# A change to a kernel

A Trainium2 kernel in Tile. Each change is traced through the code before it is run; then its result is given, and at the end why.

## The inputs

From the reference program:

~~~python
D_MODEL = 1024
BATCH = 1
SEQ = 256
DEPTH = 1
CHUNK = 64
Q_BLOCK = 128
ATT_WIDTH = D_MODEL // 2
ATT_HEAD_DIM = 64
ATT_HEADS = ATT_WIDTH // (2 * ATT_HEAD_DIM)
LRU_WIDTH = D_MODEL - ATT_WIDTH
LRU_BLOCKS = 8
LRU_BLOCK_DIM = LRU_WIDTH // LRU_BLOCKS
LRU_C = 8.0
CONV_WIDTH = 4
IN_COLS = 3 * ATT_WIDTH + 2 * LRU_WIDTH
N_EXPERTS = 32
TOP_K = 4
D_EXPERT = D_MODEL
SWIGLU_LIMIT = 7.0
SWIGLU_ALPHA = 1.702
EXPERT_BLOCK = 256
ALPHA = (2.0 * DEPTH) ** 0.25
BETA = (8.0 * DEPTH) ** -0.25
LN_EPS = 1e-5
SUBLN_EPS = 1e-5
kernel_name = "hybrid_diffattn_rglru_moe_deepnorm"
~~~

## The kernel

This version passes the check below. Parts that the changes do not touch are left out, as marked.

~~~python
import math
from contextlib import ExitStack
import concourse.bass as bass
import concourse.tile as tile
from concourse import mybir
from concourse._compat import with_exitstack
from concourse.masks import make_identity
F32 = mybir.dt.float32
F32R = mybir.dt.float32r
I32 = mybir.dt.int32
AF = mybir.ActivationFunctionType
OP = mybir.AluOpType
AX = mybir.AxisListType
ENG = mybir.EngineType
P = 128
D = 1024
T = 256
NT = T // P
KT = D // P
H = 4
NE = 32
CAP = 64
NX = 15
ALPHA = 2.0 ** 0.25
EPS = 1e-5
LAM_INIT = 0.8 - 0.6 * math.exp(-0.0)
BIG = 1e30
BIGGEST = 3.4028234663852886e38
NW1 = 6
LATE = 13
NPRE = 4
SLOTS = (0, 0, 0, 0, 2, 1, 0, 4, 0, 5)
NH = 6
NU = 4
FIN = (10, 12)
WARM = 9
SB = 4
LOP = ((0, 2, 3), (1, 3), (1, 3), (0, 1, 3), (0, 1, 2, 3), (0, 2), (1,))
RING = 1024
TKW = dict(schedule_with_timeline_sim=True)
GROUPS = [[e, e + 1] for e in range(0, NE, 2)]
@with_exitstack
def trunk(ctx, tc, x, ln0_g, ln0_b, w_in, conv_w, conv_b, w_rg_a, b_rg_a, w_rg_x, b_rg_x,
# ... lines 44 to 46 left out
    ctx.enter_context(tc.manual_schedule(engines={ENG.PE, ENG.SP}))
    V, A, PE, G, SP = nc.vector, nc.scalar, nc.tensor, nc.gpsimd, nc.sync
    PSUM = bass.MemoryType.PSUM
    keep = ctx.enter_context(tc.tile_pool(name="keep", bufs=1))
    wpool = ctx.enter_context(tc.tile_pool(name="wpool", bufs=NW1, reuse_waits="tile"))
    sb, sa, sr = ExitStack(), ExitStack(), ExitStack()
    pb = sb.enter_context(tc.tile_pool(name="pb", bufs=1, side="right"))
    pr = sr.enter_context(tc.tile_pool(name="pr", bufs=1, side="right"))
    pa = sa.enter_context(tc.tile_pool(name="pa", bufs=1))
    s1p, s2p = ExitStack(), ExitStack()
    psp = s1p.enter_context(tc.tile_pool(name="psp", bufs=4, space=PSUM, side="right"))
    pss = s2p.enter_context(tc.tile_pool(name="pss", bufs=2, space=PSUM))
    wpool2 = []
    def f32(ap):
        return ap.bitcast(F32)
    def ps1(name):
        return psp.tile([P, 512], F32, tag="ps", name=name)
    def ps2(name):
        return pss.tile([P, 2, 512], F32, tag="sc", name=name)
    acc = [keep.tile([P, D], F32, name=f"acc{t}") for t in range(NT)]
    def kunit(t, name, shape=(P, D)):
        return keep.tile(list(shape), F32, tag=f"K{t}", name=name)
    def unit(tag, name, shape=(P, 4, T), dtype=F32):
        return pa.tile(list(shape), dtype, tag=tag, name=name)
    def wtile(name, pool=0):
        return (wpool, *wpool2)[pool].tile([P, 4096], F32, tag=f"w{pool}", name=name)
    def load_in(c, parts=1, between=()):
        src = w_in[0][:, c * 512:(c + 1) * 512].rearrange("(j p) n -> p j n", p=P)
        ws = []
# ... lines 76 to 85 left out
    def load_out(c):
        ws = []
        ww = wtile(f"wout{c}").rearrange("p (h j n) -> p h j n", h=2, j=2)
        for h in range(2):
            w = ww[:, h]
            o = c * 512 + h * 256
            SP.dma_start(w, w_out[0][o:o + 256, :].rearrange("(j p) n -> p j n", p=P))
            ws.append(w)
        return ws
    def in_pair(c, jp):
        return win[c][jp // 2][:, 2 * (jp % 2):2 * (jp % 2) + 2]
    tmps = [pa.tile([P, 2, T], F32, tag="s", bufs=SB, name=f"xn{k2}") for k2 in range(SB)]
# ... lines 98 to 104 left out
    distm = pa.tile([P, 384], F32, name="distm")
    lamt = pa.tile([1, 6, 64], F32, tag="s", bufs=SB, name="lamt")
    lamr, lam2 = lamt[:, 0:4], lamt[:, 4:6]
    rows_d = pa.tile([16, P], F32, tag="rows", name="rows_d")
    rows_c = pa.tile([32, P], F32, tag="rows", name="rows_c")
    rows_1 = keep.tile([16, P], F32, name="rows_1")
    row_s = pa.tile([1, P], F32, name="row_s")
# ... lines 112 to 122 left out
    for dst, src in ((rows_c[0:16, :], conv_w[0].rearrange("w (b c) -> (w b) c", c=P)),
                     (rows_c[16:20, :], conv_b.rearrange("o (b c) -> (o b) c", c=P)),
                     (rows_c[20:24, :], b_rg_a[0].rearrange("(b two) d -> b (two d)", two=2)),
                     (rows_c[24:28, :], b_rg_x[0].rearrange("(b two) d -> b (two d)", two=2)),
                     (rows_c[28:32, :], lru_lambda.rearrange("o (b c) -> (o b) c", c=P))):
# ... lines 128 to 139 left out
    wr = pb.tile([P, KT, NE], F32, name="wr")
    SP.dma_start(wr.rearrange("p (d j) e -> p d (j e)", j=2), w_router[0].rearrange("(d p j) e -> p d (j e)", p=P, j=2))
    br = pb.tile([1, NE], F32, name="br")
    SP.dma_start(br, b_router)
    bgu = pa.tile([P, 2, 512], F32, tag="atto", name="bgu")
    bgs = [keep.tile([P, 512], F32R, name=f"bgu{i}") for i in range(2)]
# ... lines 146 to 150 left out
    nchunk = [0]
    W = {}
    seq = [(e, h) for e in range(NE - 2) for h in range(NH)]
    seq += [(NE - 2 + i // NU, i % NU) for i in range(2 * NU)]
    seq += [(e, h) for e in (NE - 2, NE - 1) for h in range(NU, NH)]
    def load_chunk():
        i = nchunk[0]
        nchunk[0] += 1
        e, h = seq[i]
        w = wtile(f"we{e}_{h}", SLOTS[i % len(SLOTS)])
        if h < NU:
            SP.dma_start(w, w_gu[0, e].rearrange("(d p j) n -> p d (j n)", p=P, j=2)[:, h])
            for j in range(2):
                W[e, 2 * h + j] = w[:, j * 2 * D:(j + 1) * 2 * D]
            return
        for g in range(2):
            s = w_down[0, e].rearrange("(g b p j) n -> p g b (j n)", g=2, p=P, j=2)[:, g, h - NU]
            c = KT + 2 * (h - NU) + g
            W[e, c] = w[:, g * 2 * D:(g + 1) * 2 * D]
            for q in (slice(0, D), slice(D, 2 * D)) if (i, g) == (len(seq) - 1, 1) else (slice(0, 2 * D),):
                SP.dma_start(W[e, c][:, q], s[:, q])
    def w_dn(e, m, j, c0, n):
        return W[e, KT + m % 2 * 2 + m // 2][:, j * D + c0:j * D + c0 + n]
    for _ in range(NPRE):
        load_chunk()
    ident = keep.tile([P, P], F32, name="ident")
    make_identity(nc, ident)
    warm = keep.tile([P, 1], F32, name="warm")
    eps_t = keep.tile([P, 1], F32, name="eps_t")
    V.memset(eps_t, EPS)
    zero_t = keep.tile([P, 1], F32, name="zero_t")
    V.memset(zero_t, 0.0)
    A.activation(warm, eps_t, AF.Sqrt)
    ones = keep.tile([P, P], F32, name="ones")
# ... lines 185 to 189 left out
    before = pb.tile([P, P], F32, name="before")
    G.memset(before, 1.0)
    G.affine_select(out=before, in_=before, pattern=[[1, P]], compare_op=OP.is_gt, fill=0.0,
                    base=0, channel_multiplier=-1)
    iota2 = keep.tile([P, 2, CAP], F32, name="iota2")
    G.iota(iota2, pattern=[[0, 2], [1, CAP]], base=1, channel_multiplier=0,
           allow_small_or_imprecise_dtypes=True)
    sq = {}
    def ln_var(st, name, pool):
        mv = pool.tile([P, 2], F32, tag="mv", bufs=2, name=f"mv_{name}")
        V.bn_aggr(mv, st)
        rs = pool.tile([P, 1], F32, tag="rs", bufs=2, name=f"rs_{name}")
        sq[name] = A.activation(rs, mv[:, 1:2], AF.Sqrt, bias=eps_t, scale=1.0)
        return mv, rs
    def ln_finish(st, name, pool):
        mv, rs = ln_var(st, name, pool)
        V.reciprocal(rs, rs)
        return mv, rs
    def split(hi, src, lo, eng=None, act=True):
        if act:
            A.activation(hi, src, AF.Copy)
        else:
            V.tensor_copy(hi, src)
        return (eng or V).tensor_sub(lo, src, f32(hi))
    def bcast_row(ps, rows, j, start=True, stop=True):
        PE.matmul(ps, ident[:16, j:j + 1].to_broadcast([16, P]), rows, start=start, stop=stop, skip_group_check=True)
    def pairs(ap):
        return ap.rearrange("p (d q j) -> p d j q", q=P, j=2)
    def small_transpose(dst, src, ps, rows):
        PE.matmul(ps[:, :rows], src, ident[:rows, :rows], start=True, stop=True)
        V.tensor_copy(dst, ps[:, :rows])
    def pieces(name):
        return [pr.tile([P, 1024], F32R, tag=tag, bufs=n, name=f"{tag}{name}") for tag, n in (("hi", 4), ("lo", 3))]
    halves = {}
    def f32hi(c, jp):
        halves[c, jp] = [t.rearrange("p (j n) -> p j n", j=2) for t in pieces(f"{c}_{jp}")]
        return halves[c, jp][0]
    def split_lo(c, jp):
        hi, lo = halves[c, jp]
        (G if jp in LOP[c] else V).tensor_sub(lo, in_pair(c, jp), f32(hi))
    def split_in(c):
        last = None
        for jp in range(4):
            hi, lo = [t.rearrange("p (j n) -> p j n", j=2) for t in pieces(f"{c}_{jp}")]
            i = split(hi, in_pair(c, jp), lo, G if jp in LOP[c] else V)
            halves[c, jp] = hi, lo
            if jp not in LOP[c]:
                last = i
        return last
    def split_out(c):
        for j in range(4):
            if (c, j) == (1, 3):
                hi = pr.tile([P, 1024], F32R, tag="hi", bufs=4, name="hio1_3")
                lo = keep.tile([P, D], F32R, tag="K1", name="loo1_3")
            else:
                hi, lo = pieces(f"o{c}_{j}")
            split(hi, wout[c][j // 2][:, j % 2], lo, G if j in LOP[5 + c] else V)
            halves[5 + c, j] = hi, lo
    lps = [ps2(f"lnb{i}") for i in range(2)]
    wps = [lps[1][:, i] for i in range(2)]
    def busy(n, ps=None):
        for i in range(n):
            PE.matmul(wps[0][:, :P] if ps is None else ps, ident, ident, start=True, stop=True)
    busy(WARM)
    gb = pa.tile([P, 2, KT], F32, name="gb")
    hold = pr.tile([P, 1024], F32R, tag="hi", bufs=4, name="hold")
    V.memset(f32(hold[:, 0:1]), 0.0)
    xh = pr.tile([P, KT, T], F32R, tag="xh", name="xh")
    pst = [psp.tile([P, 2, T], F32, tag="ps", name=f"xT{k2}") for k2 in range(4)]
    st0 = [pa.tile([P, 2, 6], F32, tag="st", bufs=2, name=f"st0_{t}") for t in range(NT)]
    def stats(t, h):
        V.bn_stats(st0[t][:, h], xt[t][:, h * 512:(h + 1) * 512])
    def rows_n(t, mv, rs):
        V.tensor_scalar(xt[t], xt[t], mv[:, 0:1], rs, op0=OP.subtract, op1=OP.mult)
        for k in range(KT):
            PE.transpose(pst[k // 2][:, k % 2, t * P:(t + 1) * P], xt[t][:, k * P:(k + 1) * P], ident)
    def lnb_rows(i, ks):
        for k in ks:
            bcast_row(lps[i][:, k // 4, k % 4 * P:(k % 4 + 1) * P], rows_d, i * KT + k, k % 4 == 0)
    def scaled(k2):
        tmp = tmps[k2]
# ... lines 271 to 281 left out
    def rest(k2):
        sl = slice(2 * k2, 2 * k2 + 2)
        return V.tensor_sub(xo[:, sl], tmps[k2], f32(xh[:, sl]))
    with tc.manual_schedule(engines={ENG.DVE, ENG.Activation}):
# ... lines 286 to 316 left out
    def passes(c, jp, j, k, m):
        hi, lo = halves[c, jp]
        ms = slice(m * P, (m + 1) * P)
        return (hi[:, j, ms], xh[:, k]), (hi[:, j, ms], xo[:, k]), (lo[:, j, ms], xh[:, k])
    def proj(c, ps, ks, ms=(0, 1, 2, 3)):
        for k in ks:
            for m in ms:
                for i, (a, b) in enumerate(passes(c, k // 2, k % 2, k, m)):
                    PE.matmul(ps[m // 2][:, m % 2], a, b, start=k == 0 and m % 2 == 0 and i == 0,
                              stop=k == KT - 1 and i == 2, skip_group_check=True)
    def pj(c):
        return [psp.tile([P, 2, T], F32, tag="ps", name=f"pj{c}_{h}") for h in range(2)]
# ... lines 329 to 331 left out
    ps = pj(0)
# ... lines 333 to 336 left out
    ps = pj(1)
# ... lines 338 to 346 left out
    lams = pa.tile([1, 2], F32, name="lams")
    lam1 = pa.tile([1, 1], F32, name="lam1")
    lam = pa.tile([P, 1], F32, name="lam")
    with tc.issue_after(ln_xo.ins):
        V.tensor_mul(lam2, lamr[:, 0::2, :], lamr[:, 1::2, :])
    V.tensor_reduce(lams, lam2, axis=AX.X, op=OP.add)
    A.activation(lams, lams, AF.Exp)
    V.tensor_sub(lam1, lams[:, 0:1], lams[:, 1:2])
    V.tensor_scalar(lam1, lam1, LAM_INIT, None, op0=OP.add)
    ps = ps2("ps_lam")[:, 0]
# ... lines 357 to 363 left out
    def scores(h):
# ... lines 365 to 370 left out
        s = pa.tile([P, 2, 384], F32, tag="s", bufs=SB, name=f"s{h}")
# ... lines 372 to 374 left out
        mx = pa.tile([P, 2, 2], F32, tag="mx", bufs=2, name=f"mx{h}")
        zs = pa.tile([P, 2, 2], F32, tag="zs", bufs=2, name=f"zs{h}")
# ... lines 377 to 395 left out
    pc = pa.tile([P, 8, 4], F32, name="pc")
# ... lines 397 to 409 left out
    csp = pa.tile([P, 4], F32, name="csp")
    e1 = pa.tile([P, 4], F32, name="e1")
    s1 = pa.tile([P, 4], F32, name="s1")
    z1 = pa.tile([P, 4], F32, name="z1")
    h1 = pa.tile([P, 4], F32, name="h1")
    ncsp = pa.tile([P, 4], F32, name="ncsp")
    V.scalar_tensor_tensor(e1, pc[:, 7], -1.0, pc[:, 7], op0=OP.mult, op1=OP.max)
    A.activation(e1, e1, AF.Exp, scale=-1.0)
    G.tensor_scalar(s1, e1, 2.0, None, op0=OP.add)
# ... lines 419 to 426 left out
    G.tensor_scalar(h1, h1, 2.0, None, op0=OP.mult)
    G.tensor_scalar(csp, pc[:, 7], -1.0, 0.0, op0=OP.mult, op1=OP.max)
    G.tensor_add(csp, csp, h1)
    G.tensor_scalar(ncsp, csp, 8.0, None, op0=OP.mult)
# ... lines 431 to 433 left out
    def values(ks):
        for k in ks:
            hi, lo = halves[2, k // 2]
            for t in range(NT):
                ts = slice(t * P, (t + 1) * P)
                for i, (a, b) in enumerate(((xh[:, k, ts], hi[:, k % 2]), (xo[:, k, ts], hi[:, k % 2]),
                                            (xh[:, k, ts], lo[:, k % 2]))):
                    PE.matmul(vps[t], a, b, start=k == 0 and i == 0, stop=k == KT - 1 and i == 2)
    def weights_t(h):
        ps = ps1(f"aT{h}")
        for i in range(3):
            PE.transpose(ps[:, i * P:(i + 1) * P], sm[h][:, 0, i * P:(i + 1) * P], ident)
        A.activation(sm[h][:, 1], ps[:, :384], AF.Copy)
# ... lines 447 to 455 left out
    for which, dst, bi in ((0, r_t, 5), (1, i_t, 6)):
        for h in range(2):
            ps = psp.tile([P, 2, T], F32, tag="ps", name=f"gate{which}_{h}")
# ... lines 459 to 477 left out
    V.scalar_tensor_tensor(th, a2, 1.0, th, op0=OP.add, op1=OP.mult)
# ... lines 479 to 482 left out
    two = keep.tile([P, 64], F32, name="two")
# ... lines 484 to 486 left out
    gsub = pa.tile([P, 1], F32, name="gsub")
    gb1 = keep.tile([P, 2, KT], F32, name="gb1")
    ps = ps1("gb1_ps")
    small_transpose(gsub, row_s, ps, 1)
    V.tensor_scalar(gsub, gsub, 1.0 - LAM_INIT, None, op0=OP.mult)
    ps = ps1("gb1_ps")
# ... lines 493 to 497 left out
    on = unit("U2", "on", (P, NT, H, P))
    ms = pa.tile([P, NT, H], F32, name="ms")
# ... lines 500 to 517 left out
    wrg = pb.tile([P, KT, NE], F32, name="wrg")
    wrb = pb.tile([P, KT, NE], F32, name="wrb")
    wsum = pb.tile([P, 2, NE], F32, name="wsum")
    cwb = pb.tile([P, 2, NE], F32, name="cwb")
# ... lines 522 to 525 left out
    atth = pa.tile([P, 4, T], F32R, tag="atth", name="atth")
    atto = pa.tile([P, 4, T], F32R, tag="atto", name="atto")
# ... lines 528 to 553 left out
    ps = ps2("cw_ps")[:, 0]
# ... lines 555 to 557 left out
    mix = [[ps1(f"mix{t}_{n}") for n in range(2)] for t in range(NT)]
    def out_mm(t, n, h, o, hl, first, last):
        ts, ns = slice(t * P, (t + 1) * P), slice(n * 512, (n + 1) * 512)
        for i, (a, b) in enumerate(((h[:, ts], hl[0][:, ns]), (o[:, ts], hl[0][:, ns]), (h[:, ts], hl[1][:, ns]))):
            PE.matmul(mix[t][n], a, b, start=first and i == 0, stop=last and i == 2)
# ... lines 563 to 566 left out
    def out_rec(t, n, js=range(4)):
        for j in js:
            out_mm(t, n, rech[:, j], reco[:, j], halves[6, j], False, j == 3)
    pgu, begun, picks = [], {}, {}
    sgu, smc = ExitStack(), ExitStack()
    def open_pgu():
        pgu.append(sgu.enter_context(tc.tile_pool(name="pgu", bufs=3, space=PSUM, reuse_waits="tile")))
    def begin_gu(e, bs=range(2), pk=None):
        ps = begun.setdefault(e, {})
        if not ps:
            picks[e] = keep.tile([P, 2, CAP], F32R, tag="pick", bufs=2, name=f"pick{e}")
            src = pk[:, :, None] if pk is not None else two.rearrange("p (g c) -> p g c", g=2)[:, :, e:e + 1]
            A.activation(picks[e], src.to_broadcast([P, 2, CAP]), AF.Copy)
        for b in bs:
            ps[b] = pgu[-1].tile([P, 512], F32, tag="gu", name=f"h{e}_{b}")
            PE.matmul(ps[b], picks[e].rearrange("p g w -> p (g w)"), bgs[b], start=True, stop=False,
                      skip_group_check=True)
    def hint(label, cond):
        tc.mark_branch_hint_location(label, cond, [ENG.PE])
    n1 = [kunit(t, f"n1_{t}") for t in range(NT)]
    rT = pr.tile([P, KT, T], F32, tag="xh", name="rT")
    sel = keep.tile([P, NT, NE], F32, name="sel")
    gate = keep.tile([P, NT, NE], F32, name="gate")
    posm = keep.tile([P, NT, NE], F32, name="posm")
    st1 = [pb.tile([P, 2, 6], F32, tag="st", bufs=2, name=f"st1_{t}") for t in range(NT)]
    def residual(t, n):
        ns = slice(n * 512, (n + 1) * 512)
        V.scalar_tensor_tensor(acc[t][:, ns], acc[t][:, ns], ALPHA, mix[t][n], op0=OP.mult, op1=OP.add)
        V.bn_stats(st1[t][:, n], acc[t][:, ns])
    def rows_t(t, n):
        ps = ps2(f"rT{t}_{n}")[:, 0] if t == 0 else ps1(f"rT{t}_{n}")
        for j in range(4):
            k = n * 4 + j
            PE.transpose(ps[:, j * P:(j + 1) * P], pairs(acc[t])[:, k // 2, k % 2], ident)
        return A.activation(rT[:, n * 4:n * 4 + 4, t * P:(t + 1) * P], ps.rearrange("p (j n) -> p j n", j=4), AF.Copy)
    def logits(t, ps, ks=range(KT)):
        for k in ks:
            PE.matmul(ps, rT[:, k, t * P:(t + 1) * P], wrg[:, k], start=k == 0, stop=k == KT - 1)
    def small(tag, t, n):
        return pb.tile([P, n], F32, tag=tag, bufs=2, name=f"{tag}{t}")
    L, rem = [], []
    def top4(t, ps, mv, rs):
        nm, lb = small("nm", t, 1), small("lb", t, NE)
        m, z = small("m8", t, 8), small("z", t, NE + 4)
        l, r = keep.tile([P, NE + 4], F32, name=f"L{t}"), keep.tile([P, 2], F32, name=f"rem{t}")
# ... lines 612 to 623 left out
    def normal(t, mv, rs, nm=None):
        if nm is None:
            V.tensor_scalar(n1[t], acc[t], mv[:, 0:1], rs, op0=OP.subtract, op1=OP.mult)
        else:
            A.activation(n1[t], acc[t], AF.Identity, bias=nm, scale=rs)
        G.memset(acc[t], 0.0)
# ... lines 630 to 654 left out
    def hot_tile(es, n, tag):
        return keep.tile([P, NT, n], F32, tag=f"S{tag}", name=f"S{es[0]}")
    def hot_rows(S, t, width, pm, eng):
        for i in range(S.shape[-1] // width):
            last = eng.tensor_scalar(S[:, t, i * width:(i + 1) * width], iota2[:, 0, 0:width], pm[:, t, i:i + 1],
                                     None, op0=OP.is_equal)
        return last
    def gather(es, width, pm, eng, tag):
        S = hot_tile(es, len(es) * width, tag)
        for t in range(NT):
            hot_rows(S, t, width, pm, eng)
        return S, [], tag
    def gather_ps(S, ps, k, t, start):
        n = S.shape[-1]
        PE.matmul(ps[:, (k % 4) * n:(k % 4 + 1) * n], pairs(n1[t])[:, k // 2, k % 2], S[:, t],
                  start=start, stop=t == NT - 1, skip_group_check=True)
    def gather_out(S, xg, ps, k):
        n = S.shape[-1]
        o, s = xg[:, k % 4], ps[:, (k % 4) * n:(k % 4 + 1) * n]
        g, b = gb1[:, 0, k:k + 1], gb1[:, 1, k:k + 1]
        if k >= 4:
            V.tensor_scalar(o, s, g, b, op0=OP.mult, op1=OP.add)
        else:
            A.activation(o, s, AF.Identity, bias=b, scale=g)
    def gather_tile(S, tag, half):
        return wk.tile([P, 4, S.shape[-1]], F32, tag=f"xg{tag}", bufs=2 if tag == "o" else 3, name=f"xg{half}")
    def gather_mm(S, xg, tag, half):
        xg.append(gather_tile(S, tag, half))
        ps = mc("xg_ps")
        ks = range(half * 4, half * 4 + 4)
        for k in ks:
            for t in range(NT):
                gather_ps(S, ps, k, t, t == 0)
        for k in ks:
            gather_out(S, xg[half], ps, k)
    pos = [ps1(f"pos{t}")[:, :NE] for t in range(NT)]
    cps = ps1("cnt_ps")
    spx = ExitStack()
    px = spx.enter_context(tc.tile_pool(name="px", bufs=1, space=PSUM, reuse_waits="tile"))
    xps = [px.tile([P, 512], F32, name="xg_ps0")] + [ps1("xg_ps1")] * 3
    S0 = hot_tile(GROUPS[0], 2 * CAP, "g")
    def placed(t):
        V.scalar_tensor_tensor(posm[:, t], pos[t], 1.0, sel[:, t], op0=OP.add, op1=OP.mult)
        return hot_rows(S0, t, CAP, posm, V)
# ... lines 699 to 709 left out
    cnt = keep.tile([P, NE], F32, name="cnt")
# ... lines 711 to 715 left out
    wk = loop.enter_context(tc.tile_pool(name="wk", bufs=2, side="right", reuse_waits="tile"))
# ... lines 717 to 723 left out
    for i in range(5):
        wpool2.append(ctx.enter_context(tc.tile_pool(name=f"wpool{i + 2}", bufs=1, reuse_waits="tile")))
        if i == 2:
            bd = wpool2[2].tile([P, 2 * D], F32, name="bd")
    for _ in range(len(SLOTS) - NPRE):
# ... lines 729 to 733 left out
    pdn = loop.enter_context(tc.tile_pool(name="pdn", bufs=1, space=PSUM, reuse_waits="tile", side="right"))
    pmc = [smc.enter_context(tc.tile_pool(name="pmc", bufs=3, space=PSUM, reuse_waits="tile", side="right"))]
    def mc(name):
        return pmc[-1].tile([P, 512], F32, tag="gu", name=name)
    def gu_mm(e, xg, o, mid=None):
        if e not in begun or len(begun[e]) < 2:
            begin_gu(e, [b for b in range(2) if b not in begun.get(e, {})])
        ps = begun.pop(e)
        order = [(k, b) for k in range(KT - 2) for b in range(2)]
        order += [(k, b) for b in range(2) for k in range(KT - 2, KT)]
        for i, (k, b) in enumerate(order):
            if mid:
                mid(i)
            for g in range(2):
                c0 = g * D + b * 512
                PE.matmul(ps[b][g * CAP:(g + 1) * CAP], xg[k // 4][:, k % 4, o:o + CAP],
                          W[e, k][:, c0:c0 + 512],
                          start=False, stop=k == KT - 1, skip_group_check=True)
        return ps
    def swiglu(e, ps, b, g):
        ns = slice(b * 256, (b + 1) * 256)
        l = wk.tile([P, 256], F32, tag="l", name=f"l{e}")
        s = wk.tile([P, 256], F32, tag="sg", name=f"sg{e}")
        V.tensor_scalar(g[:, ns], ps[b][:, 0::2], 7.0, None, op0=OP.min)
        A.activation(s, g[:, ns], AF.Sigmoid, scale=1.702)
        V.tensor_scalar(l, ps[b][:, 1::2], 7.0, -7.0, op0=OP.min, op1=OP.max)
        V.scalar_tensor_tensor(l, l, 1.0, g[:, ns], op0=OP.add, op1=OP.mult)
        V.tensor_mul(g[:, ns], l, s)
    def act_t(e, g, b, at):
        ps = mc(f"actT_ps{e}")
        gj = g[:, b * 256:(b + 1) * 256].rearrange("p (u j) -> p j u", j=2)
        for j in range(2):
            PE.transpose(ps[:, j * P:(j + 1) * P], gj[:, j], ident)
        A.activation(at, ps[:, :2 * P].rearrange("p (c n) -> p c n", c=2), AF.Copy)
    def gtile(e):
        return wk.tile([P, 512], F32, tag="g", bufs=1, name=f"g{e}")
    def down_mm(e, at, ps, c):
        b, g = c // 2, c % 2
        for j in range(2):
            for n in range(2):
                gs = slice((n + e) % 2 * CAP, (n + e) % 2 * CAP + CAP)
                PE.matmul(ps[n][gs], at[:, 2 * b + j, g * CAP:(g + 1) * CAP], w_dn(e, 2 * g + b, j, n * 512, 512),
                          start=c + j == 0, stop=c + j == 4, skip_group_check=True)
    def dtiles(e):
        return [pdn.tile([P, 512], F32, tag=f"dn{n}", name=f"y{e}_{n}") for n in range(2)]
    def ytile(e, n):
        return wk.tile([P, 512], F32, tag=f"y{n}", bufs=1, name=f"ysb{e}_{n}")
    def gate_rows(e):
        sg = wk.tile([P, NT, 3 * CAP], F32, tag="sgate", bufs=1, name=f"sgate{e}")
        for i in range(3):
            for t in range(NT):
                o = e + i % 2
                G.tensor_scalar(sg[:, t, i * CAP:(i + 1) * CAP], iota2[:, 0], posm[:, t, o:o + 1],
                                gate[:, t, o:o + 1], op0=OP.is_equal, op1=OP.mult)
        return sg
    def gate_t(e, sg):
        ps = mc(f"gt_ps{e}").rearrange("p (n t) -> p n t", n=2)
        for n in range(2):
            for t in range(NT):
                PE.transpose(ps[:, n, t * P:(t + 1) * P], sg[:, t, n * CAP:n * CAP + P], ident)
        gt = wk.tile([P, 2, T], F32, tag="gtT", bufs=1, name=f"gtT{e}")
        A.activation(gt, ps, AF.Copy)
        return gt
    def combine(t, n, y, gt, pp):
        PE.matmul(pp, gt[:, n, t * P:(t + 1) * P], y, start=True, stop=True)
        ns = slice(n * 512, (n + 1) * 512)
        V.tensor_add(acc[t][:, ns], acc[t][:, ns], pp)
    start = keep.tile([P, NE], F32, name="start")
    upto = keep.tile([P, NE], F32, name="upto")
    posx = keep.tile([P, NT, NE], F32, name="posx")
    todo_x = keep.tile([1, NX + 1], I32, name="todo_x")
    def plan():
        xs = wk.tile([P, NE], F32, tag="sg", name="xs")
        V.tensor_scalar(xs, cnt, float(CAP), None, op0=OP.is_gt)
        for j in range(2, T // CAP):
            V.scalar_tensor_tensor(xs, cnt, float(j * CAP), xs, op0=OP.is_gt, op1=OP.add)
        V.tensor_tensor_scan(upto, ones[:, :NE], xs, 0.0, op0=OP.mult, op1=OP.add)
        V.tensor_sub(start, upto, xs)
        for t in range(NT):
            V.scalar_tensor_tensor(posx[:, t], start, float(CAP), posm[:, t], op0=OP.mult, op1=OP.add)
        le = wk.tile([1, NX, NE], F32, tag="l", bufs=2, name="le")
        lst = wk.tile([1, NX + 1], F32, tag="pm", name="lst")
        V.tensor_tensor(le, upto[:1, None, :].to_broadcast([1, NX, NE]),
                        iota2[:1, 0, :NX, None].to_broadcast([1, NX, NE]), op=OP.is_lt)
        V.tensor_copy(lst[:, 0:1], upto[:1, NE - 1:])
        V.tensor_reduce(lst[:, 1:], le, axis=AX.X, op=OP.add)
        V.tensor_scalar(lst[:, 1:], lst[:, 1:], float(NE - 1), None, op0=OP.min)
        V.tensor_copy(todo_x, lst)
    def extra(i):
        key = f"x{i}"
        ex = nc.values_load(todo_x[0:1, i + 1:i + 2], engines=[ENG.SP], min_val=0, max_val=NE - 1)
        for h in range(NH):
            w = wtile(f"w{key}_{h}", SLOTS[nchunk[0] % len(SLOTS)] if i == 0 else 0)
            nchunk[0] += 1
            if h < NU:
                SP.dma_start(w, w_gu[0][bass.ds(ex, 1)].rearrange("o (d p j) n -> p (o d) (j n)", p=P, j=2)[:, h])
                for j in range(2):
                    W[key, 2 * h + j] = w[:, j * 2 * D:(j + 1) * 2 * D]
            else:
                src = w_down[0][bass.ds(ex, 1)].rearrange("o (g b p j) n -> p (o g) b (j n)", g=2, p=P, j=2)
                for g in range(2):
                    c = KT + 2 * (h - NU) + g
                    W[key, c] = w[:, g * 2 * D:(g + 1) * 2 * D]
                    SP.dma_start(W[key, c], src[:, g, h - NU])
        m = wk.tile([P, NE], F32, tag="mx", bufs=1, name=f"m{key}")
        V.tensor_scalar(m, upto, float(i), None, op0=OP.is_gt)
        V.scalar_tensor_tensor(m, start, float(i), m, op0=OP.is_le, op1=OP.mult)
        pm, gm = [wk.tile([P, NT], F32, tag=tag, bufs=1, name=f"{tag}{key}") for tag in ("pmx", "gmx")]
        for dst, src in ((pm, posx), (gm, gate)):
            tmp = wk.tile([P, NT, NE], F32, tag="l", bufs=2, name=f"t{key}")
            V.tensor_mul(tmp, src, m[:, None, :].to_broadcast([P, NT, NE]))
            V.tensor_reduce(dst, tmp, axis=AX.X, op=OP.add)
        V.tensor_scalar(pm, pm, -float((i + 1) * CAP), None, op0=OP.add)
        tmp = wk.tile([P, 2, NE], F32, tag="l", bufs=2, name=f"p{key}")
        pk = wk.tile([P, 2], F32, tag="pkx", bufs=1, name=f"pk{key}")
        V.tensor_mul(tmp, two.rearrange("p (g c) -> p g c", g=2), m[:, None, :].to_broadcast([P, 2, NE]))
        V.tensor_reduce(pk, tmp, axis=AX.X, op=OP.add)
        S = hot_tile([key], 2 * CAP, "g")[:, :, :CAP]
        sg = wk.tile([P, NT, 2 * CAP], F32, tag="sg", bufs=2, name=f"sgate{key}")
        for t in range(NT):
            V.tensor_scalar(S[:, t], iota2[:, 0], pm[:, t:t + 1], None, op0=OP.is_equal)
            V.tensor_scalar(sg[:, t].rearrange("p (n c) -> p n c", n=2), iota2, pm[:, t:t + 1], gm[:, t:t + 1],
                            op0=OP.is_equal, op1=OP.mult)
        xg = []
        for half in range(2):
            xg.append(gather_tile(S, "g", f"{key}_{half}"))
            ps = mc("xg_ps")
            ks = range(half * 4, half * 4 + 4)
            for k in ks:
# ... lines 863 to 866 left out
        ps = mc(f"gt_ps{key}")
        for t in range(NT):
            PE.transpose(ps[:, t * P:(t + 1) * P], sg[:, t], ident)
        gt = wk.tile([P, 2, T], F32, tag="gtT", bufs=1, name=f"gtT{key}")[:, 0]
        A.activation(gt, ps[:, :T], AF.Copy)
        begin_gu(key, pk=pk)
        h = gu_mm(key, xg, 0)
# ... lines 874 to 876 left out
        at = wk.tile([P, 4, P], F32, tag="actT", bufs=1, name=f"actT{key}")
        for b in range(2):
            act_t(key, g, b, at[:, 2 * b:2 * b + 2])
        ps = dtiles(key)[0]
        for c in range(4):
            b, g = c // 2, c % 2
            for j in range(2):
                for n in range(2):
                    PE.matmul(ps[n * CAP:(n + 1) * CAP], at[:, 2 * b + j, g * CAP:(g + 1) * CAP],
                              w_dn(key, 2 * g + b, j, n * 512, 512),
                              start=c + j == 0, stop=c + j == 4, skip_group_check=True)
        y = ytile(key, 0)
        A.activation(y, ps, AF.Copy)
        for t in range(NT):
            for n in range(2):
                ns = slice(n * CAP, (n + 1) * CAP)
                PE.matmul(fps[t][n], gt[ns, t * P:(t + 1) * P], y[ns], start=False, stop=True, skip_group_check=True)
    def extras(n, i=0):
        with tc.If(n > i, preferred_fallthrough_block=True, label=f"extra{i}"):
            extra(i)
            if i < NX - 1:
                extras(n, i + 1)
    where = {e: (i, j) for i, g in enumerate(GROUPS) for j, e in enumerate(g)}
    xgs = {0: (S0, [xg0], "g")}
    def need(i, eng, half):
        if i < len(GROUPS):
            es = GROUPS[i]
            if i not in xgs:
                xgs[i] = gather(es, CAP, posm[:, :, es[0]:es[-1] + 1], eng, "g")
            gather_mm(*xgs[i], half)
    def start_acc(n):
        w = bd
        ns = slice(n * 512, (n + 1) * 512)
        gT = wk.tile([NE + 1, T], F32, tag="l", name=f"gT{n}")
        ps = mc(f"gT{n}")
        for t in range(NT):
            PE.transpose(ps[:NE, t * P:(t + 1) * P], gate[:, t], ident)
        V.memset(gT[NE:NE + 1], ALPHA)
        V.tensor_copy(gT[:NE], ps[:NE, :T])
        pg = mc(f"g1_{n}")
        PE.matmul(pg, ones[:1], w[:1, D + n * 512:D + (n + 1) * 512], start=True, stop=True)
        for t in range(NT):
            tmp = gtile(f"x{n}_{t}")
            ab = mc(f"ab{n}_{t}")
            V.scalar_tensor_tensor(tmp, n1[t][:, ns], ALPHA, pg, op0=OP.mult, op1=OP.mult)
            PE.matmul(ab, gT[:, t * P:(t + 1) * P], w[:NE + 1, ns], start=True, stop=True)
            V.tensor_add(tmp, tmp, ab)
            V.tensor_add(acc[t][:, ns], acc[t][:, ns], tmp)
# ... lines 925 to 931 left out
    def ahead(e, h):
        while nchunk[0] < min(len(seq), NH * e + h + len(SLOTS)):
            load_chunk()
    def first(e, mid=None):
        gi, gj = where[e]
        ps = gu_mm(e, xgs[gi][1], gj * CAP, mid)
        ahead(e, NU)
        g = gtile(e)
        for b in range(2):
            swiglu(e, ps, b, g)
        return g
    def finish(t):
        if pend:
            for n in range(2):
                combine(t, n, pend[0][n], pend[1], mc(f"cb{e}_{n}"))
    pend = None
    for e in range(NE - 1):
        g = first(e, lambda i: e == 0 and i == 6 and need(0, V, 1))
        if e == 1:
            plan()
        finish(e % 2)
# ... lines 953 to 956 left out
        at = wk.tile([P, 4, P], F32, tag="actT", bufs=1, name=f"actT{e}")
# ... lines 958 to 967 left out
        if e < NE - 2:
            for j in range(4):
                down_mm(e, at, ps, j)
            ahead(e, NH)
# ... lines 972 to 977 left out
    pgu.append(loop.enter_context(tc.tile_pool(name="pend", bufs=2, space=PSUM, reuse_waits="tile")))
    pmc.append(pgu[-1])
    pfin = loop.enter_context(tc.tile_pool(name="pfin", bufs=1, space=PSUM, reuse_waits="tile"))
    fps = [[pfin.tile([P, 512], F32, tag=f"fin{t}_{n}", name=f"fin{t}_{n}") for n in range(2)] for t in range(NT)]
    def fin(t, a, b, ns=range(2), start=False, stop=False):
        for n in ns:
            PE.matmul(fps[t][n], a if a is ident else a[:, n, t * P:(t + 1) * P],
                      b[n] if a is not ident else b[:, n * 512:(n + 1) * 512],
                      start=start, stop=stop, skip_group_check=True)
# ... lines 987 to 989 left out
    nx = nc.values_load(todo_x[0:1, 0:1], engines=[ENG.PE, ENG.DVE, ENG.Activation, ENG.SP], min_val=0, max_val=NX)
# ... lines 991 to 994 left out
    gt = gate_t(e, sg)
    at2 = wk.tile([P, 4, P], F32, tag="xgg", bufs=3, name=f"actT{e}")
# ... lines 997 to 1002 left out
    for j in range(4):
        down_mm(e, at2, ps, j)
    of = out.rearrange("b (t p) d -> p (b t) d", p=P)
# ... lines 1006 to 1008 left out
    for t in range(NT):
        fin(t, gt, y, stop=True)
    extras(nx)
    lnw = wtile("lnc", 5)
    lnc = [lnw[:, i * D:(i + 1) * D] for i in range(2)]
    for i, row in enumerate((ln2_g, ln2_b)):
        SP.dma_start(lnc[i], row.to_broadcast([P, D]))
    st2 = [wk.tile([P, 2, 6], F32, tag="st2", name=f"st2_{t}") for t in range(NT)]
    def scaled_rows(t, n):
        ns = slice(n * 512, (n + 1) * 512)
        mv, rs = ln2[t]
        V.scalar_tensor_tensor(acc[t][:, ns], fps[t][n], mv[:, 0:1], lnc[0][:, ns], op0=OP.subtract, op1=OP.mult)
        V.scalar_tensor_tensor(acc[t][:, ns], acc[t][:, ns], rs, lnc[1][:, ns], op0=OP.mult, op1=OP.add)
    with tc.manual_schedule(engines={ENG.DVE, ENG.Activation}):
# ... lines 1023 to 1030 left out
        ns = slice(512, 1024)
        mv, rs = ln2[1]
        nm = wk.tile([P, 1], F32, bufs=1, name="nm")
# ... lines 1034 to 1038 left out
        A.activation(a, fps[1][1], AF.Identity, bias=nm, scale=rs)
# ... lines 1040 to 1045 left out
        ns = slice(n * 512, (n + 1) * 512)
        SP.dma_start(of[:, t, ns], acc[t][:, ns])
    loop.close()
_INS = ['x', 'ln0_g', 'ln0_b', 'w_in', 'conv_w', 'conv_b', 'w_rg_a', 'b_rg_a', 'w_rg_x', 'b_rg_x',
        'lru_lambda', 'lam_q1', 'lam_k1', 'lam_q2', 'lam_k2', 'subln_g', 'w_out', 'ln1_g', 'ln1_b',
        'w_router', 'b_router', 'w_gu', 'b_gu', 'w_down', 'b_down', 'ln2_g', 'ln2_b']
_OUTS = [((1, 256, 1024), 'float32')]
def kernel(**inputs):
# ... lines 1054 to 1060 left out
    for name in _INS:
        a = _np.ascontiguousarray(inputs[name])
        arrays[f"in_{name}_dram"] = a
        args.append(nc.dram_tensor(f"in_{name}_dram", a.shape, _mybir.dt.from_np(a.dtype), kind="ExternalInput").ap())
    for i, (shape, dtype) in enumerate(_OUTS):
        dt = _mybir.dt.from_np(_np.dtype(dtype))
        args.append(nc.dram_tensor(f"out_{i}_dram", shape, dt, kind="ExternalOutput").ap())
# ... lines 1068 to 1072 left out
~~~

## The check

Each version is built for the chip and then run in the instruction-level simulator with its race detector on. The run must end, and the outputs must be finite and agree with the reference within bounds. A version can fail by a data race, a semaphore race, a deadlock, NaN or inf, wrong values, a read of memory that it has not written, or a refusal by the build. The simulator fills memory that was never written with NaN and refuses most reads of bytes that still belong to an earlier tile. Tile gives a tile its slot at its first write; tiles of one tag take their slots in the order in which the code first writes them, while other ready work may be reordered; a deadlock over slots is found when the kernel is built.

## Change 1, to the kernel above

~~~diff
--- before.py
+++ after.py
@@ -20,14 +20,17 @@
 H = 4
 NE = 32
 CAP = 64
+OCAP = 32
 NX = 15
+FIXED = 4
+WIDE = 12
 ALPHA = 2.0 ** 0.25
 EPS = 1e-5
 LAM_INIT = 0.8 - 0.6 * math.exp(-0.0)
 BIG = 1e30
 BIGGEST = 3.4028234663852886e38
 NW1 = 6
-LATE = 13
+LATE = 21
 NPRE = 4
 SLOTS = (0, 0, 0, 0, 2, 1, 0, 4, 0, 5)
 NH = 6
@@ -153,18 +156,32 @@
     seq = [(e, h) for e in range(NE - 2) for h in range(NH)]
     seq += [(NE - 2 + i // NU, i % NU) for i in range(2 * NU)]
     seq += [(e, h) for e in (NE - 2, NE - 1) for h in range(NU, NH)]
+    def by_register(ex):
+        return (w_gu[0][bass.ds(ex, 1)].rearrange("o (d p j) n -> p (o d) (j n)", p=P, j=2),
+                w_down[0][bass.ds(ex, 1)].rearrange("o (g b p j) n -> p (o g) b (j n)", g=2, p=P, j=2))
+    rows = {}
+    def rows_of(e):
+        if e not in rows:
+            if e < FIXED:
+                rows[e] = (w_gu[0, e].rearrange("(d p j) n -> p d (j n)", p=P, j=2),
+                           w_down[0, e].rearrange("(g b p j) n -> p g b (j n)", g=2, p=P, j=2))
+            else:
+                rows[e] = by_register(nc.values_load(who[0][0:1, e:e + 1], engines=[ENG.SP], min_val=0, max_val=NE - 1))
+        return rows[e]
+    who = []
     def load_chunk():
         i = nchunk[0]
         nchunk[0] += 1
         e, h = seq[i]
         w = wtile(f"we{e}_{h}", SLOTS[i % len(SLOTS)])
+        gu, down = rows_of(e)
         if h < NU:
-            SP.dma_start(w, w_gu[0, e].rearrange("(d p j) n -> p d (j n)", p=P, j=2)[:, h])
+            SP.dma_start(w, gu[:, h])
             for j in range(2):
                 W[e, 2 * h + j] = w[:, j * 2 * D:(j + 1) * 2 * D]
             return
         for g in range(2):
-            s = w_down[0, e].rearrange("(g b p j) n -> p g b (j n)", g=2, p=P, j=2)[:, g, h - NU]
+            s = down[:, g, h - NU]
             c = KT + 2 * (h - NU) + g
             W[e, c] = w[:, g * 2 * D:(g + 1) * 2 * D]
             for q in (slice(0, D), slice(D, 2 * D)) if (i, g) == (len(seq) - 1, 1) else (slice(0, 2 * D),):
@@ -571,11 +588,16 @@
     sgu, smc = ExitStack(), ExitStack()
     def open_pgu():
         pgu.append(sgu.enter_context(tc.tile_pool(name="pgu", bufs=3, space=PSUM, reuse_waits="tile")))
+    swapped = {}
+    def at_place(name, e):
+        if e >= FIXED:
+            return swapped[name]
+        return {"pos": posm, "gate": gate, "two": two.rearrange("p (g c) -> p g c", g=2)}[name]
     def begin_gu(e, bs=range(2), pk=None):
         ps = begun.setdefault(e, {})
         if not ps:
             picks[e] = keep.tile([P, 2, CAP], F32R, tag="pick", bufs=2, name=f"pick{e}")
-            src = pk[:, :, None] if pk is not None else two.rearrange("p (g c) -> p g c", g=2)[:, :, e:e + 1]
+            src = pk[:, :, None] if pk is not None else at_place("two", e)[:, :, e:e + 1]
             A.activation(picks[e], src.to_broadcast([P, 2, CAP]), AF.Copy)
         for b in bs:
             ps[b] = pgu[-1].tile([P, 512], F32, tag="gu", name=f"h{e}_{b}")
@@ -783,8 +805,8 @@
         for i in range(3):
             for t in range(NT):
                 o = e + i % 2
-                G.tensor_scalar(sg[:, t, i * CAP:(i + 1) * CAP], iota2[:, 0], posm[:, t, o:o + 1],
-                                gate[:, t, o:o + 1], op0=OP.is_equal, op1=OP.mult)
+                G.tensor_scalar(sg[:, t, i * CAP:(i + 1) * CAP], iota2[:, 0], at_place("pos", e)[:, t, o:o + 1],
+                                at_place("gate", e)[:, t, o:o + 1], op0=OP.is_equal, op1=OP.mult)
         return sg
     def gate_t(e, sg):
         ps = mc(f"gt_ps{e}").rearrange("p (n t) -> p n t", n=2)
@@ -798,19 +820,58 @@
         PE.matmul(pp, gt[:, n, t * P:(t + 1) * P], y, start=True, stop=True)
         ns = slice(n * 512, (n + 1) * 512)
         V.tensor_add(acc[t][:, ns], acc[t][:, ns], pp)
-    start = keep.tile([P, NE], F32, name="start")
-    upto = keep.tile([P, NE], F32, name="upto")
-    posx = keep.tile([P, NT, NE], F32, name="posx")
-    todo_x = keep.tile([1, NX + 1], I32, name="todo_x")
+    star = wk.tile([P, NE], F32, tag="star", bufs=1, name="star")
+    start = wk.tile([P, NE], F32, tag="start", bufs=1, name="start")
+    upto = wk.tile([P, NE], F32, tag="upto", bufs=1, name="upto")
+    posx = wk.tile([P, NT, NE], F32, tag="posx", bufs=1, name="posx")
+    todo_x = wk.tile([1, NX + 1], I32, tag="todo_x", bufs=1, name="todo_x")
     def plan():
+        def tmp(n=1):
+            return wk.tile([P, n, NE], F32, tag="l", bufs=2, name="tmp")
+        m8 = wk.tile([P, 8], F32, tag="mx", bufs=1, name="m8")
+        V.max(m8, cnt[:, FIXED:])
+        V.memset(star[:, :FIXED], 0.0)
+        V.tensor_scalar(star[:, FIXED:], cnt[:, FIXED:], m8[:, 0:1], None, op0=OP.is_equal)
+        t0 = tmp()[:, 0]
+        V.tensor_tensor_scan(t0, ones[:, :NE], star, 0.0, op0=OP.mult, op1=OP.add)
+        V.scalar_tensor_tensor(star, t0, 1.0, star, op0=OP.is_le, op1=OP.mult)
+        it = iota2[:1, 0, :NE]
+        lst = wk.tile([1, NE + 1], F32, tag="pm", name="lst")
+        t0 = tmp()[:1, 0]
+        V.tensor_scalar(t0, it, -1.0, float(WIDE + 1), op0=OP.mult, op1=OP.add)
+        V.tensor_mul(t0, t0, star[:1])
+        V.scalar_tensor_tensor(lst[:, :NE], it, -1.0, t0, op0=OP.add, op1=OP.add)
+        t0 = tmp()[:1, 0]
+        V.tensor_mul(t0, it, star[:1])
+        V.tensor_reduce(lst[:, NE:], t0, axis=AX.X, op=OP.add)
+        V.tensor_scalar(lst[:, WIDE:WIDE + 1], lst[:, NE:], -1.0, None, op0=OP.add)
+        V.tensor_copy(lst[:, NE:], m8[:1, 0:1])
+        who.append(wk.tile([1, NE + 1], I32, tag="who", bufs=1, name="who"))
+        V.tensor_copy(who[0], lst)
+        sw = star[:, None, :].to_broadcast([P, 2, NE])
+        for name in ("pos", "gate", "two"):
+            src = at_place(name, 0)
+            dst = swapped[name] = wk.tile([P, 2, NE], F32, tag=f"{name}_s", bufs=1, name=f"{name}_s")
+            d = tmp(2)
+            V.tensor_sub(d, src[:, :, WIDE:WIDE + 1].to_broadcast([P, 2, NE]), src)
+            V.tensor_mul(d, d, sw)
+            V.tensor_add(dst, src, d)
+            d = tmp(2)
+            V.tensor_mul(d, src, sw)
+            V.tensor_reduce(dst[:, :, WIDE], d, axis=AX.X, op=OP.add)
+    def plan_rest():
         xs = wk.tile([P, NE], F32, tag="sg", name="xs")
-        V.tensor_scalar(xs, cnt, float(CAP), None, op0=OP.is_gt)
+        past = wk.tile([P, NE], F32, tag="l", bufs=2, name="past")
+        V.scalar_tensor_tensor(past, star, -float(OCAP), cnt, op0=OP.mult, op1=OP.add)
+        V.tensor_scalar(xs, past, float(CAP), None, op0=OP.is_gt)
         for j in range(2, T // CAP):
-            V.scalar_tensor_tensor(xs, cnt, float(j * CAP), xs, op0=OP.is_gt, op1=OP.add)
+            V.scalar_tensor_tensor(xs, past, float(j * CAP), xs, op0=OP.is_gt, op1=OP.add)
         V.tensor_tensor_scan(upto, ones[:, :NE], xs, 0.0, op0=OP.mult, op1=OP.add)
         V.tensor_sub(start, upto, xs)
+        V.tensor_scalar(xs, start, float(CAP), -float(CAP), op0=OP.mult, op1=OP.add)
+        V.scalar_tensor_tensor(xs, star, -float(OCAP), xs, op0=OP.mult, op1=OP.add)
         for t in range(NT):
-            V.scalar_tensor_tensor(posx[:, t], start, float(CAP), posm[:, t], op0=OP.mult, op1=OP.add)
+            V.tensor_add(posx[:, t], posm[:, t], xs)
         le = wk.tile([1, NX, NE], F32, tag="l", bufs=2, name="le")
         lst = wk.tile([1, NX + 1], F32, tag="pm", name="lst")
         V.tensor_tensor(le, upto[:1, None, :].to_broadcast([1, NX, NE]),
@@ -821,20 +882,19 @@
         V.tensor_copy(todo_x, lst)
     def extra(i):
         key = f"x{i}"
-        ex = nc.values_load(todo_x[0:1, i + 1:i + 2], engines=[ENG.SP], min_val=0, max_val=NE - 1)
+        gu, down = by_register(nc.values_load(todo_x[0:1, i + 1:i + 2], engines=[ENG.SP], min_val=0, max_val=NE - 1))
         for h in range(NH):
-            w = wtile(f"w{key}_{h}", SLOTS[nchunk[0] % len(SLOTS)] if i == 0 else 0)
+            w = wtile(f"w{key}_{h}", SLOTS[nchunk[0] % len(SLOTS)] if i == 0 else (2, 1, 4, 5)[(6 * i + h) % 4])
             nchunk[0] += 1
             if h < NU:
-                SP.dma_start(w, w_gu[0][bass.ds(ex, 1)].rearrange("o (d p j) n -> p (o d) (j n)", p=P, j=2)[:, h])
+                SP.dma_start(w, gu[:, h])
                 for j in range(2):
                     W[key, 2 * h + j] = w[:, j * 2 * D:(j + 1) * 2 * D]
             else:
-                src = w_down[0][bass.ds(ex, 1)].rearrange("o (g b p j) n -> p (o g) b (j n)", g=2, p=P, j=2)
                 for g in range(2):
                     c = KT + 2 * (h - NU) + g
                     W[key, c] = w[:, g * 2 * D:(g + 1) * 2 * D]
-                    SP.dma_start(W[key, c], src[:, g, h - NU])
+                    SP.dma_start(W[key, c], down[:, g, h - NU])
         m = wk.tile([P, NE], F32, tag="mx", bufs=1, name=f"m{key}")
         V.tensor_scalar(m, upto, float(i), None, op0=OP.is_gt)
         V.scalar_tensor_tensor(m, start, float(i), m, op0=OP.is_le, op1=OP.mult)
@@ -843,7 +903,7 @@
             tmp = wk.tile([P, NT, NE], F32, tag="l", bufs=2, name=f"t{key}")
             V.tensor_mul(tmp, src, m[:, None, :].to_broadcast([P, NT, NE]))
             V.tensor_reduce(dst, tmp, axis=AX.X, op=OP.add)
-        V.tensor_scalar(pm, pm, -float((i + 1) * CAP), None, op0=OP.add)
+        V.tensor_scalar(pm, pm, -float(i * CAP), None, op0=OP.add)
         tmp = wk.tile([P, 2, NE], F32, tag="l", bufs=2, name=f"p{key}")
         pk = wk.tile([P, 2], F32, tag="pkx", bufs=1, name=f"pk{key}")
         V.tensor_mul(tmp, two.rearrange("p (g c) -> p g c", g=2), m[:, None, :].to_broadcast([P, 2, NE]))
@@ -854,9 +914,9 @@
             V.tensor_scalar(S[:, t], iota2[:, 0], pm[:, t:t + 1], None, op0=OP.is_equal)
             V.tensor_scalar(sg[:, t].rearrange("p (n c) -> p n c", n=2), iota2, pm[:, t:t + 1], gm[:, t:t + 1],
                             op0=OP.is_equal, op1=OP.mult)
-        xg = []
+        xgt = ytile(key, 0).rearrange("p (h k c) -> p h k c", h=2, k=4)
+        xg = [xgt[:, half] for half in range(2)]
         for half in range(2):
-            xg.append(gather_tile(S, "g", f"{key}_{half}"))
             ps = mc("xg_ps")
             ks = range(half * 4, half * 4 + 4)
             for k in ks:
@@ -867,7 +927,7 @@
         ps = mc(f"gt_ps{key}")
         for t in range(NT):
             PE.transpose(ps[:, t * P:(t + 1) * P], sg[:, t], ident)
-        gt = wk.tile([P, 2, T], F32, tag="gtT", bufs=1, name=f"gtT{key}")[:, 0]
+        gt = wk.tile([P, T], F32, tag="gto", bufs=1, name=f"gtT{key}")
         A.activation(gt, ps[:, :T], AF.Copy)
         begin_gu(key, pk=pk)
         h = gu_mm(key, xg, 0)
@@ -877,7 +937,7 @@
         at = wk.tile([P, 4, P], F32, tag="actT", bufs=1, name=f"actT{key}")
         for b in range(2):
             act_t(key, g, b, at[:, 2 * b:2 * b + 2])
-        ps = dtiles(key)[0]
+        ps = mc(f"y{key}")
         for c in range(4):
             b, g = c // 2, c % 2
             for j in range(2):
@@ -885,12 +945,71 @@
                     PE.matmul(ps[n * CAP:(n + 1) * CAP], at[:, 2 * b + j, g * CAP:(g + 1) * CAP],
                               w_dn(key, 2 * g + b, j, n * 512, 512),
                               start=c + j == 0, stop=c + j == 4, skip_group_check=True)
-        y = ytile(key, 0)
+        y = ytile(key, 1)
         A.activation(y, ps, AF.Copy)
         for t in range(NT):
             for n in range(2):
                 ns = slice(n * CAP, (n + 1) * CAP)
                 PE.matmul(fps[t][n], gt[ns, t * P:(t + 1) * P], y[ns], start=False, stop=True, skip_group_check=True)
+    wide = {}
+    def at_wide(label, *parts):
+        with tc.If(wide["n"] > CAP, preferred_fallthrough_block=True, label=label):
+            for part in parts:
+                part()
+    def wide_begin():
+        e = WIDE
+        pm = wk.tile([P, NT, 1], F32, tag="pm", name="pmw")
+        V.tensor_scalar(pm, at_place("pos", e)[:, :, e:e + 1], -float(CAP), None, op0=OP.add)
+        xg = gather([e], OCAP, pm, V, "o")
+        for half in range(2):
+            gather_mm(*xg, half)
+        sg = wk.tile([P, NT, P], F32, tag="sg", name="sgatew")
+        for t in range(NT):
+            V.tensor_scalar(sg[:, t, :OCAP], iota2[:, 0, 0:OCAP], pm[:, t, 0:1], at_place("gate", e)[:, t, e:e + 1],
+                            op0=OP.is_equal, op1=OP.mult)
+            V.tensor_copy(sg[:, t, OCAP:].rearrange("p (g c) -> p g c", c=OCAP),
+                          sg[:, t, None, :OCAP].to_broadcast([P, P // OCAP - 1, OCAP]))
+        ps = mc("gtw_ps")
+        for t in range(NT):
+            PE.transpose(ps[:, t * P:(t + 1) * P], sg[:, t], ident)
+        gt = wk.tile([P, T], F32, tag="gto", bufs=1, name="gtTw")
+        A.activation(gt, ps[:, :T], AF.Copy)
+        pick = wk.tile([P, 2, P], F32R, tag="l", name="pickw")
+        V.memset(f32(pick), 0.0)
+        for b in range(2):
+            V.tensor_copy(pick[:, b].rearrange("p (g b c) -> p b g c", g=2, b=2)[:, b], picks[e][:, :, :OCAP])
+        h = mc("hw")
+        for b in range(2):
+            PE.matmul(h, pick[:, b], bgs[b], start=b == 0, stop=False, skip_group_check=True)
+        wide.update(xg=xg[1], gt=gt, h=h)
+    def wide_mm(d):
+        for k in (2 * d, 2 * d + 1):
+            for g in range(P // OCAP):
+                PE.matmul(wide["h"][g * OCAP:(g + 1) * OCAP], wide["xg"][k // 4][:, k % 4], W[WIDE, k][:, g * 512:(g + 1) * 512],
+                          start=False, stop=k == KT - 1, skip_group_check=True)
+    def wide_act():
+        wide["g"] = wk.tile([P, 256], F32, tag="go", bufs=1, name="gw")
+        swiglu("w", [wide["h"]], 0, wide["g"])
+    def wide_down():
+        ng, n = P // OCAP, 256
+        ao = wk.tile([P, 2, P], F32, tag="l", name="actTw")
+        act_t("w", wide["g"], 0, ao)
+        ps = mc("yw_ps")
+        for k in range(KT):
+            for g in range(ng):
+                m, j = k // 2, k % 2
+                PE.matmul(ps[g * OCAP:(g + 1) * OCAP, :n], ao[:, j, m * OCAP:(m + 1) * OCAP],
+                          w_dn(WIDE, m, j, g * n, n), start=k == 0, stop=k == KT - 1, skip_group_check=True)
+        y = wk.tile([P, n], F32, tag="l", name="yw")
+        A.activation(y, ps[:, :n], AF.Copy)
+        for g in range(ng):
+            gs, ns = slice(g * OCAP, (g + 1) * OCAP), slice(g * n, (g + 1) * n)
+            pp = mc(f"cbw{g}").rearrange("p (t n) -> p t n", t=NT)
+            for t in range(NT):
+                PE.matmul(pp[:, t], wide["gt"][gs, t * P:(t + 1) * P], y[gs, :], start=True, stop=True,
+                          skip_group_check=True)
+            for t in range(NT):
+                V.tensor_add(acc[t][:, ns], acc[t][:, ns], pp[:, t])
     def extras(n, i=0):
         with tc.If(n > i, preferred_fallthrough_block=True, label=f"extra{i}"):
             extra(i)
@@ -902,7 +1021,7 @@
         if i < len(GROUPS):
             es = GROUPS[i]
             if i not in xgs:
-                xgs[i] = gather(es, CAP, posm[:, :, es[0]:es[-1] + 1], eng, "g")
+                xgs[i] = gather(es, CAP, at_place("pos", es[0])[:, :, es[0]:es[-1] + 1], eng, "g")
             gather_mm(*xgs[i], half)
     def start_acc(n):
         w = bd
@@ -946,9 +1065,19 @@
                 combine(t, n, pend[0][n], pend[1], mc(f"cb{e}_{n}"))
     pend = None
     for e in range(NE - 1):
-        g = first(e, lambda i: e == 0 and i == 6 and need(0, V, 1))
+        if e == WIDE:
+            at_wide("wide", wide_begin)
+        g = first(e, lambda i: (e == 0 and i == 6 and need(0, V, 1),
+                                e == WIDE and i in (4, 8, 12) and at_wide(f"wide{i}", lambda: wide_mm(i // 4 - 1))))
+        if e == WIDE:
+            at_wide("wide16", lambda: wide_mm(3), wide_act)
         if e == 1:
             plan()
+        if e == FIXED:
+            plan_rest()
+        if e == WIDE - 1:
+            wide["n"] = nc.values_load(who[0][0:1, NE:NE + 1], engines=[ENG.PE, ENG.DVE, ENG.Activation],
+                                       min_val=0, max_val=T)
         finish(e % 2)
         if e % 2 == 0:
             sg = gate_rows(e)
@@ -968,6 +1097,8 @@
         if e < NE - 2:
             for j in range(4):
                 down_mm(e, at, ps, j)
+            if e == WIDE:
+                at_wide("wide_down", wide_down)
             ahead(e, NH)
         if e % 2:
             pend = [ytile(e, n) for n in range(2)], gt
@@ -1000,6 +1131,7 @@
         down_mm(e - 1, at, ps, j)
         if todo:
             todo.pop(0)()
+    extras(nx)
     for j in range(4):
         down_mm(e, at2, ps, j)
     of = out.rearrange("b (t p) d -> p (b t) d", p=P)
@@ -1008,7 +1140,6 @@
     V.tensor_copy(y[1], ps[1])
     for t in range(NT):
         fin(t, gt, y, stop=True)
-    extras(nx)
     lnw = wtile("lnc", 5)
     lnc = [lnw[:, i * D:(i + 1) * D] for i in range(2)]
     for i, row in enumerate((ln2_g, ln2_b)):
~~~

### Trace

**1. Hunks in order.**
- Constants: `OCAP`, `FIXED`, `WIDE`; `LATE` 13 to 21.
- `load_chunk` takes sources from `rows_of(e)`; from expert 4 on the row is a register read out of `who`.
- `begin_gu`, `gate_rows`, `need` read through `at_place`.
- `start`, `upto`, `posx`, `todo_x` move from `keep` to `wk`; `star`, `who`, `pos_s`, `gate_s`, `two_s` are new.
- `plan` is split, with `plan_rest` at e = 4.
- `extra`: weight pools, `xg` in tag `y0`, `gt` in `gto`, result bank from `mc`, offset `i * CAP`.
- New `wide_*` under `tc.If`: tags `So`, `xgo`, `go`, `gto`, `l`, `sg`, `pm`, and `mc` banks.
- `extras(nx)` moves before the last `down_mm`.

**2. Is `who` written before the first register load?** Ten chunks are loaded first (0..9, experts 0 and 1). `ahead(0,4)` stops at 14, `ahead(0,6)` at 16, `ahead(1,4)` at 20. `plan()` is then traced at e = 1. `ahead(1,6)` stops at 22, and `ahead(2,4)` at 26, so chunk 24 (expert 4) comes after `V.tensor_copy(who[0], lst)`. Group 2 (experts 4, 5) is needed later than e = 1 by the same pairing. Closed for the printed calls.

**3. Arithmetic of `plan`.** `V.max` sees 28 columns. `star` marks equal counts; the scan with `is_le` 1 keeps only the first tie. `it` is e+1, so t0 = 13-(e+1) = 12-e. With the star at s, `lst[s]` = s + 12-s = 12. The reduce gives s+1, and minus 1 goes to `lst[12]`. `lst[32]` becomes the count. For s = 12, `lst[12]` = 12. The three copies do the same swap: column s gets column 12, and the reduce fills column 12 with column s. Positions are small integers, so `src + (w - src)` is exact; gates move by about a rounding. In tag `l` (bufs=2) every third tile reuses a slot whose last reader is already traced. Values are right.

**4. Overflow positions.** Old: posm + 64·start - 64(i+1). New: posm + 64·start - 64 - 32·star - 64i. These are equal without the star; with it, blocks begin past 96. `past > 64` means count > 96 for the star. Unselected rows have posm 0 and start <= i, so the result is at most -64 and matches no iota value. `extra` uses original indices throughout (`posx`, `gate`, `two`, `todo_x`). Closed.

**5. Wide gather and bias.** pm = pos - 64, so 65..96 become 1..32. S is [P,2,32] and `ps` uses four 32-column groups, each finished over t before the next start. Both halves fit `xgo` with bufs=2. The four `mc` tiles are xg, xg, gtw, hw; the fourth reuses the first bank after its readers. `pick[:, b]` gets blocks 2g+b; `h` block q holds gate/up columns q·512, and bias g·1024 + b·512 is the same q. The first pick matmul has start and covers 128 partitions, so the later start=False writes accumulate as the Trainium skill on PSUM states. `V.memset(f32(pick), 0.0)` writes through the F32 view before F32R reads. Zero is exact under rounding; the Trainium skill does not say that a builder rejects it. Some risk remains. `picks[WIDE]` needs `begin_gu(12)` before e = 12; those loop lines are left out.

**6. Wide products.** `wide_mm(0..2)` take k = 0..5 at i = 4, 8, 12, and `wide_mm(3)` takes 6, 7. Outputs start at partitions 0, 32, 64, 96, legal column tiles. `act_t` gives act index q·256+2u+j, and `w_dn(12, m, j, ...)` has rows m·256+2p+j. Down outputs occupy four quadrants of one bank; each start clears only its own quadrant. The combine has K = 32 rows at `gs`, with a separate `mc` tile per g, so row tiles do not share a bank at once. Both t halves are complete writes. Matches.

**7. Does `ahead(12, NU)` overwrite weights that `wide_mm(3)` still reads?** `ahead` goes to 72+4+10 = 86. Chunk 85 takes `SLOTS[5]` = 1, bufs=1, the slot of chunk 75 = W[12,6], W[12,7]. `wide_mm(3)` reads those after the call. The release waits for all accessors, so the DMA waits for the block: no overwrite. Can it hang? SP stands at chunk 85; PE needs nothing from chunks 85 on before `wide16`, since chunks 76, 77 are already queued. The If condition's register is on PE, DVE, Activation only, and the block has no SP instruction. No cycle follows, unless the builder fences SP at the If.

**8. Conditional blocks' engines.** `wide_begin` uses V for one-hots and copies, A for activations, V/A in `gather_out`; there is no GpSimd. `wide["n"]` is loaded at e = 11 on those three, range 0..256. Every branch has one condition, so tiles written in one are read only when it ran.

**9. Moved extras.** Live across them: dn banks, `at2` in `xgg`, `gt` in `gtT`, W of e31 h4/h5. `extra` avoids dn (uses `mc`), `xgg` (uses y0) and `gtT` (uses `gto`). Chunks 190, 191 lie in pool 0. Extra 0 takes indices 192..197, pools 0,0,2,1,0,4; the pool 0 slots are those of 182, 183, 186, gate/up weights already used. Extra 1: pools 4,5,2,1,4,5. h4 waits for h0's readers in `gu_mm`, which need only h0..h3; SP issues those first. Pool 5 last held chunk 189, e30 h5, read by `down_mm(e-1)` before extras. Extra 14 has the same shape. In the two-bank `pend` pool, h takes two, then `act_t` twice, then y, each after the former's readers. The e = 31 `y` tiles are first written after extras; y0/y1 of the earlier pair are presumably consumed in `todo`, whose body is left out. The fps sums gain start=False terms in another order, harmless.

**10. Space.** Weights 98304+65536+8192 = 172032. Printed `keep`: acc 8192, K 8192, bgs 4096, rows_1, ident, ones, iota2 2048, pick and Sg 2048, So 256, small ones about 1700: near 26528. Printed `wk`: xgg 6144, xgo 1024, l 3840, sg 2048, g 2048, y 4096, sgate 1536, gtT 2048, actT 2048, go and gto 2048, plan tiles 1632, rest about 832: 29344. Sum 227904 of 229376 active. With the skill's 16 KiB descriptor scratch the passing version, near 223 KB, would not fit either, so `RING = 1024` evidently shrinks it, leaving 228352. About 448 bytes remain, while some tiles are unseen. This is tight and not decided.

**11. Weighing.** Values, slots and bank use close. The riskiest new access is chunk 85's DMA into the tile `wide_mm(3)` reads, closed by the release after all accessors and by SP being absent from the If's engines. Open risks are the narrow space total, the F32 memset under an F32R operand, and fencing at an If. None is shown to fail, so the forecast is a pass.

Verdict before the run: it passes the check (chance of passing: 69 in 100).

### Result

The version passed the check. It also gave the right result on a Trainium2 chip.

## Why change 1 passed

A near version deadlocked:

~~~text
DeadlockException: Deadlock detected!
Tile wx0_0_5965 (needed by I-5954, BassTileConditionalBlock from kernel.py::1014) is waiting for a slot of tag 'w0' of pool 'wpool' (bufs=6); only 2 of that tag's slots are held (by we31_4_5789, we31_5_5792), but this control-flow block can't start until as many are free as its body uses.
If the tiles on a line above must be live at the same time, raise bufs= for their tag or give some of them another tag.
  line 1199, in kernel: with _tile.TileContext(nc, **TKW) as tc:
~~~

From that version to this one:

~~~diff
--- before.py
+++ after.py
@@ -885,5 +885,5 @@
         gu, down = by_register(nc.values_load(todo_x[0:1, i + 1:i + 2], engines=[ENG.SP], min_val=0, max_val=NE - 1))
         for h in range(NH):
-            w = wtile(f"w{key}_{h}", SLOTS[nchunk[0] % len(SLOTS)] if i == 0 else 0)
+            w = wtile(f"w{key}_{h}", SLOTS[nchunk[0] % len(SLOTS)] if i == 0 else (2, 1, 4, 5)[(6 * i + h) % 4])
             nchunk[0] += 1
             if h < NU:
@@ -915,7 +915,7 @@
             V.tensor_scalar(sg[:, t].rearrange("p (n c) -> p n c", n=2), iota2, pm[:, t:t + 1], gm[:, t:t + 1],
                             op0=OP.is_equal, op1=OP.mult)
-        xg = []
+        xgt = ytile(key, 0).rearrange("p (h k c) -> p h k c", h=2, k=4)
+        xg = [xgt[:, half] for half in range(2)]
         for half in range(2):
-            xg.append(gather_tile(S, "g", f"{key}_{half}"))
             ps = mc("xg_ps")
             ks = range(half * 4, half * 4 + 4)
@@ -928,5 +928,5 @@
         for t in range(NT):
             PE.transpose(ps[:, t * P:(t + 1) * P], sg[:, t], ident)
-        gt = wk.tile([P, 2, T], F32, tag="gtT", bufs=1, name=f"gtT{key}")[:, 0]
+        gt = wk.tile([P, T], F32, tag="gto", bufs=1, name=f"gtT{key}")
         A.activation(gt, ps[:, :T], AF.Copy)
         begin_gu(key, pk=pk)
@@ -946,5 +946,5 @@
                               w_dn(key, 2 * g + b, j, n * 512, 512),
                               start=c + j == 0, stop=c + j == 4, skip_group_check=True)
-        y = ytile(key, 0)
+        y = ytile(key, 1)
         A.activation(y, ps, AF.Copy)
         for t in range(NT):
~~~

The riskiest edit is `extras(nx)` moving ahead of the last `down_mm(e, at2, ps, j)`. Expert 31's down weights, chunks 190 and 191, both in pool 0, are then still to be read.

The deciding rule comes from the message: a control-flow block "can't start until as many are free as its body uses". In the near version every extra with i > 0 took all six weight tiles from `w0`, so the body wanted all six slots. `we31_4` and `we31_5` held two, and their readers follow the block: a cycle.

Now only extra 0 uses `w0`. Its indices 192 to 197 give pools 0, 0, 2, 1, 0, 4: three `w0` tiles against four free slots. Later extras use `(2, 1, 4, 5)[(6 * i + h) % 4]`. Chunk 189, last in pool 5, is read by `down_mm(e - 1, ...)` before the block.

`at2` (tag `xgg`) and `gt` (tag `gtT`, bufs=1) also stay live across the block, so moving the extras' `xg` to `y0` and `gt` to `gto` likely avoids the same wait; not run separately. With `y0` holding `xg`, the result goes to `y1`. In the kernel before the change, `extras(nx)` came after all of these readers.

The trace in hindsight. Step 9 decided it: it lists dn banks, `at2`, `gt` and expert 31's down weights as live, and counts the pools of extras 0 and 1 correctly. It did not state the block's all-at-once slot rule or the count of three needed against four free.

Step 11 ranked chunk 85 as the riskiest access, while the near failure lay at the moved `extras(nx)`.

Step 9's "presumably consumed in `todo`", step 5's `picks[WIDE]` and step 2's pairing rest on left-out lines; step 10's reading of `RING = 1024` is a guess. The result settles the space doubt, the F32 memset under an F32R operand and the feared fence of SP at an If.

To carry over. When a conditional block moves ahead of the last readers of earlier tiles that its body does not use, and a fixed engine order (here `manual_schedule` on PE) keeps those readers behind it, count for each tag the slots these tiles still hold across it and the slots its whole body uses, nested blocks included; the sum must fit bufs.
